# A change to a kernel

A Trainium2 kernel in raw Bass. Each change is traced through the code before it is run; then its result is given, and at the end why.

## The inputs

From the reference program:

~~~python
D_MODEL = 2048
BATCH = 1
SEQ = 512
DEPTH = 1
N_MIXERS = 3
GRID_W = 64
BRANCH_W = D_MODEL
NORM_EPS = 1e-6
POOL_WINDOWS = (2, 4, 8, 16)
N_POOL_GROUPS = 4
POOL_GROUP_DIM = BRANCH_W // N_POOL_GROUPS
GLA_HEADS = 4
GLA_KEY_W = D_MODEL // 2
GLA_VAL_W = BRANCH_W
GLA_DK = GLA_KEY_W // GLA_HEADS
GLA_DV = GLA_VAL_W // GLA_HEADS
GLA_LOWRANK = 16
GLA_TAU = 16.0
GLA_CHUNK = 64
ATTN_HEAD_DIM = 128
ATTN_HEADS = BRANCH_W // ATTN_HEAD_DIM
ATTN_KV_HEADS = 4
ATTN_GROUP = ATTN_HEADS // ATTN_KV_HEADS
ATTN_Q_W = ATTN_HEADS * ATTN_HEAD_DIM
ATTN_KV_W = ATTN_KV_HEADS * ATTN_HEAD_DIM
ATTN_BLOCK = 128
ROPE_AXIS_DIM = ATTN_HEAD_DIM // 2
ROPE_THETA = 10000.0
HEAD_DIM = 64
A_Q_HEADS = 12
A_KV_HEADS = 4
A_GROUP = A_Q_HEADS // A_KV_HEADS
WINDOW = 128
BLOCK = 128
B_HEADS = 12
C_HEADS = 4
C_HEAD_DIM = 128
MEM_TOKENS = 256
N_BRANCHES = 3
A_WIDTH = A_Q_HEADS * HEAD_DIM
A_KV_WIDTH = A_KV_HEADS * HEAD_DIM
B_WIDTH = B_HEADS * HEAD_DIM
C_WIDTH = C_HEADS * C_HEAD_DIM
def setup_inputs(seed=0):
    out = dict(first_inputs(seed))
    for name, value in second_inputs(seed + 1).items():
        if name != "x":
            out[name + "_2"] = value
    return out
def setup_inputs(seed=0):
    import zlib
    import numpy as np
    out = dict(_drawn_inputs(seed))
    spreads = {}
    factors = {'b_mod': 4.053,
     'pool_scale': 2.941,
     'norm_gain_2': 8.0,
     'mem_norm_gain_2': 8.0,
     'q_gain_a_2': 8.0,
     'k_gain_a_2': 8.0,
     'sinks_a_2': 200.0,
     'q_gain_b_2': 8.0,
     'k_gain_b_2': 8.0,
     'q_gain_c_2': 8.0,
     'k_gain_c_2': 8.0}
    for name, (base, spread) in spreads.items():
        noise = np.random.default_rng([zlib.crc32(name.encode()), seed]).standard_normal(out[name].shape)
        drawn = base * np.exp(spread * noise) if base else spread * noise
        out[name] = __import__('jax').numpy.asarray(drawn.astype(out[name].dtype))
    for name, factor in factors.items():
        out[name] = (out[name] * factor).astype(out[name].dtype)
    return out
~~~

## The kernel

This version passes the check below. Parts that the changes do not touch are left out, as marked.

~~~python
from contextlib import ExitStack, contextmanager
import numpy as np
import concourse.bass as bass
from concourse import mybir
F32 = mybir.dt.float32
F32R = mybir.dt.float32r
ACT = mybir.ActivationFunctionType
ALU = mybir.AluOpType
P = 128
D = 2048
T = 512
KT = D // P
# ... lines 13 to 16 left out
ROW = T + 2 * PAD
HEAD = 64
GROUPS = 3
HEADS_A, HEADS_B, HEADS_C = 12, 12, 4
EPS = 1e-6
# ... lines 22 to 71 left out
class At:
# ... lines 73 to 86 left out
    def value(self):
        return self.c if self.i is None else self.i.register * self.k + self.c
    def lowest(self):
        return self.c if self.i is None else self.i.first * self.k + self.c
    def positive(self):
        assert self.i is None or self.lowest() > 0
        return self.lowest() > 0
    def pick(self, size=1):
        return slice(self.c, self.c + size) if self.i is None else bass.ds(self.value(), size)
ONE = 1
def program(nc, stream, wmod, cvec, xT, memT, cols_in, const_in, dist_in, x_store, c_store, mkv_store, sig_store, silu_store, out):
    ctx = ExitStack()
    with ctx:
        def sem(name):
            return ctx.enter_context(nc.semaphore(name))
        KB = 1024
# ... lines 103 to 118 left out
        pw_lo = [sb(f"pw_lo{n}", [P, 8 * P], F32R, at_w + at * KB) for n, at in enumerate((4, 16, 20))]
        x1 = sb("x1", [P, 2, KT, T], F32R, at_x1)
        x2 = sb("x2", [P, 2, KT, T], F32R, at_x2)
        x1_hi, x1_lo = x1[:, 0, :, :], x1[:, 1, :, :]
        x2_hi, x2_lo = x2[:, 0, :, :], x2[:, 1, :, :]
        x3 = sb("x3", [P, KT, T], F32, at_x3)
        s1_0, a11, a12, s3, a22, s2_s4, s1_1, s1_2 = [
            sb(f"factor_{name}", [P, 8 * P], F32, at_x3 + 4 * KB * n) for n, name in
            enumerate(("s1_0", "a11", "a12", "s3", "a22", "s2_s4", "s1_1", "s1_2"))]
        s1 = [s1_0, s1_1, s1_2]
        cat = [at_const]
        def keep(name, shape, dt, size):
            at = cat[0]
            cat[0] += (size + 31) // 32 * 32
            assert cat[0] <= at_scratch
            return sb(name, shape, dt, at)
        ident = keep("ident", [P, P], F32, 512)
        ones = keep("ones", [P, P], F32, 512)
        blocks = keep("blocks", [P, P], F32, 512)
        edges = keep("edges", [P, 4, 2 * PAD], F32, 256)
        slopes = keep("slopes", [P, HEADS_A], F32, 48)
        causal = keep("causal", [P, P], F32, 512)
        cols = keep("cols", [P, NCOLS], F32, 4 * NCOLS)
        mod = keep("mod", [P, 3 * KT], F32, 4 * 3 * KT)
        hn_g = keep("hn_g", [P, KT], F32, 4 * KT)
        g_sq = keep("g_sq", [P, KT], F32, 4 * KT)
        mod_part = keep("mod_part", [P, 4], F32, 16)
        neg_max = keep("neg_max", [P, 8], F32, 32)
        den = keep("den", [P, 8], F32, 32)
        rden = keep("rden", [P, 8], F32, 32)
        sink_exp = keep("sink_exp", [P, 8], F32, 32)
# ... lines 150 to 155 stand in the diff
                return cols[:, a:b]
            return cols[:, (n + a).pick()] if isinstance(n, At) else cols[:, a + n:a + n + 1]
        tmp = sb("tmp", [P, 2, T], F32, at_scratch)
        var = sb("var", [P, T], F32, at_scratch + 4 * KB)
        rs = sb("rs", [P, T], F32, at_scratch + 6 * KB)
        rs_sq = sb("rs_sq", [P, T], F32, at_scratch + 8 * KB)
        urow = sb("urow", [P, ROW], F32, at_scratch + 4 * KB)
        wsum = [sb(f"wsum{n}", [P, ROW], F32, at_scratch + 4 * KB + (n + 1) * 4 * ROW) for n in range(2)]
        at_upper = at_scratch + 4 * KB + 3 * 4 * ROW
        r_x = sb("r_x", [P, T], F32, at_upper)
        sig0 = sb("sig0", [P, T], F32, at_upper)
        turn = [sb("turn0", [P, T], F32, at_scratch + 2 * KB), sb("turn1", [P, T], F32, at_upper)]
        c_rows = sb("c_rows", [P, D], F32, at_upper + 2 * KB)
        sq_a = sb("sq_a", [P, T], F32, at_upper)
        sq_b = sb("sq_b", [P, T], F32, at_scratch + 4 * KB)
        sum_a = sb("sum_a", [P, T], F32, at_scratch + 6 * KB)
        sum_b = sb("sum_b", [P, T], F32, at_scratch + 8 * KB)
        r_one = sb("r_one", [P, T], F32, at_upper + 8 * KB)
        r_both = sb("r_both", [P, T], F32, at_upper + 6 * KB)
        x_in = sb("x_in", [P, 2, T], F32, at_scratch)
        gate_sig = sb("gate_sig", [P, 3, T], F32, at_upper)
        sig_back = [gate_sig, sb("sig_back1", [P, 3, T], F32, at_scratch)]
        part = [sb("part0", [P, T], F32, at_upper + 6 * KB), sb("part1", [P, T], F32, at_scratch + 8 * KB)]
        first_term = sb("first_term", [P, T], F32, at_upper)
        second_sum = sb("second_sum", [P, T], F32, at_scratch)
        fifth_term = sb("fifth_term", [P, T], F32, at_scratch + 8 * KB)
        logits = [sb(f"logits{n}", [P, T], F32, at_upper + 2 * KB * (n + 1)) for n in range(2)]
        x_prime = sb("x_prime", [P, T], F32, at_scratch + 6 * KB)
        x_back = sb("x_back", [P, 2, T], F32, at_upper + 2 * KB)
        result = sb("result", [P, 2, T], F32, at_scratch + 2 * KB)
        at_mod = [at_x2, at_x2 + 8 * KB, at_x2 + 16 * KB, at_x2 + 24 * KB, at_x2 + 48 * KB, at_x2 + 56 * KB,
# ... lines 187 to 218 left out
        bank = [ctx.enter_context(nc.psum_tensor(f"bank{n}", [P, T], F32)) for n in range(8)]
# ... lines 220 to 223 left out
        misc = bank[7]
# ... lines 225 to 237 left out
        var_ready, rs_ready = sem("var_ready"), sem("rs_ready")
# ... lines 239 to 247 left out
        msrc_ready, misc_full, misc_free = sem("msrc_ready"), sem("misc_full"), sem("misc_free")
# ... lines 249 to 285 left out
        from_one = [*acc_free, ctx_free, misc_free, misc_full, pv_done, *result_stored,
# ... lines 287 to 298 left out
        def split_hi(act, t):
            s = t + 3
            act.drain()
            if s.i is None and s.c >= TOTAL:
# ... lines 303 to 312 left out
        def split_lo(dve, t):
            s = t + 3
            dve.drain()
            if s.i is None and s.c >= TOTAL:
# ... lines 317 to 319 left out
            nc.vector.tensor_tensor(w_lo[:, q, :], raw_quarter(s), w_hi[:, q, :].bitcast(F32),
                                    ALU.subtract).then_inc(lo_ready, 1)
        def tile_products(bank_ap, q, k, x_hi, x_lo, kx, start, stop, tokens=T):
            hi, lo = w_hi[:, q, k * P:(k + 1) * P], w_lo[:, q, k * P:(k + 1) * P]
            nc.tensor.matmul(bank_ap[:, :tokens], hi, x_hi[:, kx, :], start=start, stop=False)
            nc.tensor.matmul(bank_ap[:, :tokens], hi, x_lo[:, kx, :], start=False, stop=False)
            return nc.tensor.matmul(bank_ap[:, :tokens], lo, x_hi[:, kx, :], start=False, stop=stop)
        def panel(pe, g, r, x_hi, x_lo, between=None, tokens=T, ready=None):
            pe.wait_ge(acc_free[r.parity()], (r.half() + ONE).value())
            for q in range(4):
                if between and q in between:
                    between[q]()
                if ready is not None:
                    pe.wait_ge(ready, 4 * (q + 1))
                t = g.times(4) + q
                pe.wait_ge(lo_ready, (t + 1).value())
                for k in range(4):
                    mm = tile_products(acc[r.parity()], q, k, x_hi, x_lo, 4 * q + k, q == 0 and k == 0,
                                       q == 3 and k == 3, tokens)
                mm.then_inc(w_used, 1)
        class Factor:
            def __init__(self, l, i=None):
                self.n = At(l, 21, i)
                self.pair = At(l // 7, 3, i)
                self.o, self.j, self.slot = l % 7, l // 7 % 3, l % 3
            def ahead(self, count):
                l = self.n.c + count
                if self.n.i is None and (l >= PRODUCTS + 7 * OUT_PAIRS or self.n.c < PRODUCTS <= l):
                    return None
                return Factor(l, self.n.i)
# ... lines 350 to 358 stand in the diff
            nc.scalar.activation(rs_sq[:, :width], rs[:, :width], ACT.Square).then_inc(rs_ready, 1)
        def rstd_newton(dve, dst, width, m):
            dve.wait_ge(rs_ready, (m + 1).value())
            nc.vector.scalar_tensor_tensor(rs_sq[:, :width], rs_sq[:, :width], -0.5, var[:, :width], ALU.mult, ALU.mult)
            dve.drain()
            nc.vector.scalar_tensor_tensor(dst, rs_sq[:, :width], 1.5, rs[:, :width], ALU.add, ALU.mult)
            dve.drain()
        def tile(x, n):
            return x[:, n.pick(), :].rearrange("p a t -> p (a t)")
        LEN = {"b": [P * (n + 1) for n in range(NB)], "a": [P] + [2 * P] * (NB - 1), "c": [MEM] * NB}
        KEY0 = {"b": [0] * NB, "a": [0] + [P * n for n in range(NB - 1)], "c": [0] * NB}
        OFF = {kind: [sum(LEN[kind][:n]) for n in range(NB)] for kind in LEN}
        def rows_of(kind, slot):
            return slice(0, P) if kind == "c" else slice(HEAD * slot, HEAD * slot + HEAD)
        class Attention:
            def __init__(self, kind, job, keys):
                self.kind, self.job, self.keys = kind, job, keys
                self.heads = 1 if kind == "c" else 2
                self.head = At(job.c + 12, job.k, job.i) if kind == "c" else job.times(2)
                self.done = self.head + self.heads
                self.pairs = 2 * self.heads
                self.base = self.head.times(4)
                self.tile = job + {"a": -6, "b": 6, "c": 0}[kind]
        def block_of(kind, k):
            if kind == "c":
                return 0, k
            return k % 2, NB - 1 - k // 2
        def attend_bank(k):
            return attend[k % 4]
        READS, COPIES = 2, 4
        def together(at, beat, first):
            return [p for p in range(at.pairs) if first + p // 2 * 2 == beat] if at else []
        YZ = [9, 10, *range(9), *range(11, KT)]
        class Window:
            def __init__(self, g, r, first, prev=None, prev_n=None, misc_n=None, rs_n=None, out_n=None,
# ... lines 394 to 398 left out
                self.norms = norms if norms is not None else [] if first == "gate" else [first]
                self.panels = panels
            def norm_at(self, beat, panel_beat):
                n = (beat - panel_beat) // 4
                if (beat - panel_beat) % 4 or not 0 <= n < len(self.norms):
                    return None
                return self.norms[n], self.r + n, self.rs_n + n, None if self.misc_n is None else self.misc_n + ((self.prev == "v") + n)
        def pe_scores(pe, at, p):
# ... lines 407 to 412 left out
            for k in (2 * p, 2 * p + 1):
                slot, n = block_of(at.kind, k)
                rows, width, k0 = rows_of(at.kind, slot), LEN[at.kind][n], KEY0[at.kind][n]
# ... lines 416 to 419 left out
                nc.tensor.matmul(attend_bank(k)[:, :width], q_t[rows, n * P:(n + 1) * P],
                                 k_t[rows, k0:k0 + width], start=True, stop=True).then_inc(score_full, 1)
# ... lines 422 to 433 left out
        def pe_values(pe, at):
            pe.wait_ge(ctx_free, (at.job + ONE).value())
# ... lines 436 to 452 left out
        def pe_squares(pe, source, weights, width, m):
            pe.wait_ge(msrc_ready, (m + 1).value())
            pe.wait_ge(misc_free, (m + ONE).value())
            nc.tensor.matmul(misc[:, :width], weights[:, :], source[:, :width], start=True, stop=True).then_inc(misc_full, 1)
        def pe_split_squares(pe, weights, m):
            pe.wait_ge(msrc_ready, (m + 1).value())
            pe.wait_ge(misc_free, (m + ONE).value())
            nc.tensor.matmul(misc[:, :], weights[:, :], square_hi[:, :], start=True, stop=False)
            nc.tensor.matmul(misc[:, :], weights[:, :], square_lo[:, :], start=False, stop=True).then_inc(misc_full, 1)
        def pe_turn_values(pe, source, width, m):
            pe.wait_ge(msrc_ready, (m + 1).value())
            pe.wait_ge(misc_free, (m + ONE).value())
            for kb in range(width // P):
                mm = nc.tensor.transpose(misc[:, kb * P:(kb + 1) * P], source[:, kb * P:(kb + 1) * P], ident[:, :])
            mm.then_inc(misc_full, 1)
        def pe_window(pe, w):
            at = w.attention
            def before(beat):
# ... lines 471 to 478 left out
                norm = w.norm_at(beat, 6)
                if norm:
                    pe_split_squares(pe, ones_r if norm[0] == "qc" else blocks_r, norm[3])
# ... lines 482 to 487 left out
        def act_exp(act, at, p):
            for k in (2 * p, 2 * p + 1):
# ... lines 490 to 492 left out
                nc.scalar.activation(seg, seg, ACT.Exp, bias=neg_max[:, k:k + 1], scale=-1.0,
                                     accum_out=den[:, k:k + 1]).then_inc(exp_done, 1)
                if at.kind == "a":
                    nc.scalar.activation(sink_exp[:, k:k + 1], neg_max[:, k:k + 1], ACT.Exp,
                                         bias=sink_col[:, slot:slot + 1]).then_inc(sink_done, 1)
        def act_turned(act, at, p):
            if p == 0:
                act.wait_ge(pv_done, (at.head + ONE).value())
            for k in (2 * p, 2 * p + 1):
                slot, n = block_of(at.kind, k)
                act.wait_ge(turned_full, (at.base + (k + 1)).value())
                o, width = OFF[at.kind][n], LEN[at.kind][n]
                nc.scalar.activation(probs_t[:, slot, o:o + width], attend_bank(k)[:, :width], ACT.Copy).then_inc(turned_copied, 1)
        def act_window(act, w):
            at = w.attention
            for s in range(4 * w.panels):
                t = w.t + s
                split_hi(act, t)
                if s == 0 and w.prev == "z":
                    act.wait_ge(z_made, (w.prev_n + 1).value())
                    nc.scalar.activation(z_exp[:, :], z_t[:, :], ACT.Exp, scale=-1.0).then_inc(z_exp_ready, 1)
                if s == 0 and w.extra:
                    w.extra()
                for p in together(at, s, 1):
                    act_exp(act, at, p)
                norm = w.norm_at(s, 4)
                if norm:
                    act.wait_ge(plain_ready, (norm[2] - 7).value())
                    act.wait_ge(misc_full, (norm[3] + ONE).value())
                    nc.scalar.activation(square_hi[:, :], plain[:, :], ACT.Square).then_inc(square_hi_ready, 1)
                if s == 4 and w.first == "gate":
                    act_gate(act, 0, w.out_n)
                if s in (1, 2) and w.first == "gate":
                    nc.scalar.activation(x2_hi[:, YZ[s - 1], :], x3[:, YZ[s - 1], :], ACT.Copy).then_inc(yz_hi, 1)
                for p in together(at, s, 5):
# ... lines 528 to 534 stand in the diff
        def dve_gate(dve, r, t, b):
            dve.wait_ge(w_used, t.value())
            nc.vector.tensor_tensor(gate_sig[:, b, :], acc[r.parity()][:, :], r_both[:, :], ALU.mult).then_inc(gate_made, 1)
            dve.drain().then_inc(acc_free[r.parity()], 1)
        def dve_mask(dve, at, p):
            n = block_of("b", 2 * p)[1]
            for slot in range(2):
                if p == 0:
                    dve.wait_ge(job_loaded[slot], (at.job + 1).times(32 - 16 * slot).value())
                seg = neg_c[:, slot, n * P:(n + 1) * P]
                nc.vector.tensor_tensor(seg, seg, causal[:, :], ALU.add)
        def dve_scores(dve, at, p):
            dve.drain()
            for k in (2 * p, 2 * p + 1):
                slot, n = block_of(at.kind, k)
                width = LEN[at.kind][n]
                dve.wait_ge(score_full, (at.base + (k + 1)).value())
                if at.kind == "a":
                    bias, most = bias_a[:, slot, 2 * P - width:], neg_sink[:, slot:slot + 1]
                else:
                    bias, most = (neg_c[:, slot, :width] if at.kind == "b" else zero_c[:, :]), 3e38
                nc.vector.memset(arrived[:, k:k + 1], 0.0)
                nc.vector.tensor_tensor_reduce(
                    out=probs[:, slot, OFF[at.kind][n]:OFF[at.kind][n] + width], in0=attend_bank(k)[:, :width], in1=bias,
                    scale=-1.0, scalar=most, op0=ALU.add, op1=ALU.min, accum_out=neg_max[:, k:k + 1]).then_inc(score_read, 1)
        def dve_denominator(dve, at, p):
            dve.wait_ge(exp_done, (at.base + (2 * p + 2)).value())
            seg = slice(2 * p, 2 * p + 2)
            if at.kind == "a":
                dve.wait_ge(sink_done, (at.base + (2 * p + 2 - 48)).value())
                nc.vector.tensor_tensor(den[:, seg], den[:, seg], sink_exp[:, seg], ALU.add)
# ... lines 566 to 572 left out
        def norms_end(dve):
            rstd_newton(dve, rs[:, :], T, At(7))
            nc.vector.tensor_tensor(r_both[:, :], rs[:, :], r_one[:, :], ALU.mult)
            dve.drain()
        def forget_sum(dve, step):
# ... lines 578 to 580 left out
            ins = nc.vector.tensor_tensor(b[:HEADS_B, n:], a[:HEADS_B, n:], a[:HEADS_B, :T - n], ALU.add)
# ... lines 582 to 584 left out
        def dve_context(dve, at):
            dve.drain()
            dve.wait_ge(pv_done, (at.done + ONE).value())
# ... lines 588 to 593 left out
        def dve_window(dve, w):
            at = w.attention
            before = acc[(w.r - 1).parity()]
            for s in range(4 * w.panels):
# ... lines 598 to 604 left out
                if s == 0 and w.before is not None:
# ... lines 606 to 608 left out
                if s == 0 and w.prev == "v":
                    dve.wait_ge(w_used, t.value())
                    dve.wait_ge(misc_full, (w.misc_n + ONE).value())
# ... lines 612 to 623 left out
                norm = w.norm_at(s, 4)
                if norm:
                    dve.wait_ge(w_used, t.value())
                    nc.vector.tensor_tensor(plain[:, :], acc[norm[1].parity()][:, :], r_both[:, :], ALU.mult).then_inc(plain_ready, 1)
                    dve.drain().then_inc(acc_free[norm[1].parity()], 1)
                    nc.vector.tensor_tensor(msrc[:, :], plain[:, :], plain[:, :], ALU.mult)
                    dve.drain()
                    dve.wait_ge(square_hi_ready, (norm[2] - 7).value())
                    nc.vector.tensor_tensor(square_lo[:, :], msrc[:, :], square_hi[:, :].bitcast(F32),
                                            ALU.subtract).then_inc(msrc_ready, 1)
                if s == 4 and w.first == "gate":
                    dve_gate(dve, w.r, t, 0)
                if s in (4, 5) and w.first == "gate":
                    yz_low(dve, s - 4)
                if at and 2 <= s < 2 + at.pairs:
                    dve_denominator(dve, at, s - 2)
                if at and at.kind == "b":
                    for p in together(at, s, 0)[:1]:
                        if s > 0:
                            dve.drain()
                        dve_mask(dve, at, p)
                if s == 3 and w.prev == "v":
                    dve.wait_ge(misc_full, (w.misc_n + 1 + ONE).value())
                    nc.vector.tensor_copy(v_n[:, :, :].rearrange("p b d -> p (b d)"), misc[:, :]).then_inc(v_ready, 1)
                    dve.drain().then_inc(misc_free, 1)
                if s == 2 and w.prev == "z":
                    dve.wait_ge(z_exp_ready, (w.prev_n + 1).value())
                    nc.vector.tensor_scalar(z_exp[:, :], z_exp[:, :], 1.0, None, ALU.add)
                    dve.drain()
                if s == 5 and w.biased is not None:
                    for slot in range(2):
                        n = (w.biased - 6).times(2) + slot
                        nc.vector.tensor_scalar(bias_a[:, slot, :], dist_a[:, :], slopes[:, n.pick()], None, ALU.mult)
                        nc.vector.tensor_copy(sink_col[:, slot:slot + 1], col("sinks", n))
                    dve.drain()
                    nc.vector.tensor_scalar(neg_sink[:, :], sink_col[:, :], -1.0, None, ALU.mult)
                if s == 5 and w.prev == "z":
                    nc.vector.reciprocal(z_exp[:, :T // 2], z_exp[:, :T // 2])
                norm = w.norm_at(s, 6)
                if norm:
                    dve.wait_ge(misc_full, (norm[3] + 1 + ONE).value())
                    nc.vector.tensor_scalar(var[:, :], misc[:, :], 1.0 / (P if norm[0] == "qc" else HEAD), EPS,
                                            ALU.mult, ALU.add).then_inc(var_ready, 1)
                    dve.drain().then_inc(misc_free, 1)
                if s == 6 and w.prev == "z":
                    nc.vector.reciprocal(z_exp[:, T // 2:], z_exp[:, T // 2:])
                norm = w.norm_at(s, 7)
                if norm:
                    rstd_newton(dve, rs[:, :], T, norm[2])
                    dst, ready, gain = {"kb": (k_t, k_ready, "kg_b"), "ka": (k_t, k_ready, "kg_a"),
                                        "qb": (q_t, q_ready, "qg_b"), "qa": (q_t, q_ready, "qg_a"),
                                        "qc": (q_t, q_ready, "qg_c")}[norm[0]]
                    nc.vector.scalar_tensor_tensor(dst[:, :], plain[:, :], col(gain), rs[:, :],
                                                   ALU.mult, ALU.mult).then_inc(ready, 1)
                if s == 7 and w.prev == "z":
                    dve.drain()
                    nc.vector.tensor_tensor(z_t[:, :], z_t[:, :], z_exp[:, :], ALU.mult)
            if w.first == "gate":
                dve_context(dve, at)
        def forget_rows(pool, n):
            pool.wait_ge(score_read, (n.times(8) + 1 + ONE).value())
            for slot in range(2):
                row = n.times(2) + slot
                pool.dma_start(neg_c[:, slot, :], c_store[row.pick(), :].to_broadcast([P, T])).then_inc(job_loaded[slot], 16)
        def silu_z(pool, n):
            if n.positive():
                pool.wait_ge(ctx_free, (n + ONE).value())
            else:
                pool.wait_ge(sig_stored[0], 16 * (2 + PAIRS))
                pool.wait_ge(sig_stored[1], 16 * (1 + PAIRS))
            pool.dma_start(z_t[:, :], sig_store[KT + n.parity(), n.half().pick(), :, :].rearrange(
                "a p t -> p (a t)")).then_inc(job_loaded[0], 16)
        def pool_window(pool, w):
            if w.loads is None:
                return
            kind, n = w.loads
            if kind == "b":
                forget_rows(pool, n)
                silu_z(pool, n)
            else:
                pool.wait_ge(pv_done, (n + 24 + ONE).value())
# ... lines 705 to 707 left out
        def windows(eng, run, extra=None):
            gb, rb, ga, ra, gc, rc = (FIRST["b"], RESULT["b"], FIRST["a"], RESULT["a"], FIRST["c"], RESULT["c"])
            def b_job(j, attention):
                run(eng, Window(At(gb + 3 * j.c, 3 * j.k, j.i), At(rb + 3 * j.c, 3 * j.k, j.i),
                                "kb", "v" if attention else None, None, j.times(3) + (7 if attention else 8), j.times(2) + 8,
                                attention=attention, extra=extra if attention is None else None,
# ... lines 714 to 737 left out
            run(eng, Window(At(gc), At(rc), "qc", "z", At(11 - HEADS_B // 2), At(36), At(28), attention=last,
                            before=Attention("a", At(10), At(8)), loads=("c", At(0))))
            for i in range(1, HEADS_C + 1):
                before, last = last, Attention("c", At(11 + i), At(i))
                if i < HEADS_C:
                    run(eng, Window(At(gc + 2 * i), At(rc + 2 * i), "qc", "z", At(11 + i - HEADS_B // 2), At(36 + i), At(28 + i),
# ... lines 744 to 750 left out
        def _(sp):
# ... lines 752 to 758 left out
            def mod_rows(m):
                k = (KT + m if m < KT else m - KT if m < 2 * KT else m) * P
                if MOD_BEFORE[m] is not None:
# ... lines 762 to 809 left out
            def load_factors(pair, which):
                first = pair.i is None and pair.c in (0, PAIRS)
                tiles = KT // 2 if pair.c == PAIRS else 0
                if "a11" in which:
                    if first:
                        sp.wait_ge(t_ready, tiles + 2)
                    else:
                        sp.wait_ge(pw_lo_ready, ((pair - 1).times(7) + 1).value())
                        if pair.i is None:
# ... lines 819 to 838 left out
            def load_s1(pair, j, tile=None):
                if tile is not None:
# ... lines 841 to 904 left out
        def _(pe):
# ... lines 906 to 933 left out
            for j in range(4):
                pe.wait_ge(hs_ready, 4 * (j + 1))
                for o in range(FRONT):
                    if j == 0 and o < 2:
                        pe.wait_ge(acc_free[o], HEADS_C + ONE)
                    if j == 0 and o == 1:
                        mem_later(2 * HEADS_C)
                    if j == 0 and o == 7:
                        pe.wait_ge(misc_free, 2 * HEADS_C + ONE)
# ... lines 943 to 949 left out
            def group(grp, g, r):
                pe.wait_ge(pooled_ready, 4 * grp + 4)
                for q in range(4):
                    n = At(r + q)
                    pe.wait_ge(acc_free[n.parity()], (n.half() + ONE).value())
# ... lines 955 to 960 left out
            for j in range(4):
                pe.wait_ge(h_ready, 4 * (j + 1))
                for o in range(FRONT):
                    if j == 0 and o < 2:
                        pe.wait_ge(acc_free[o], RESULT["gate_a"] // 2 + ONE)
# ... lines 966 to 1017 left out
            pe.wait_ge(score_read, 1 + ONE)
# ... lines 1019 to 1028 left out
            def branches(g, r, ready=None):
                tiles = HEADS_A * HEAD // P, HEADS_B * HEAD // P, HEADS_C
                ends = [sum(tiles[:n + 1]) for n in range(3)]
                for q in range(4):
                    if ready is not None:
                        pe.wait_ge(ready, max(YZ.index(k) for k in range(4 * q, 4 * q + 4)) + 1)
                    pe.wait_ge(lo_ready, (g.times(4) + (q + 1)).value())
                    for k in range(4):
# ... lines 1037 to 1039 left out
                        if first:
                            pe.wait_ge(acc_free[(r + b).parity()], ((r + b).half() + ONE).value())
# ... lines 1042 to 1059 left out
        def _(act):
# ... lines 1061 to 1066 left out
            def memory_squares(p):
                act.wait_ge(mem_loaded[p], 16)
                nc.scalar.activation(mem_squares[:, p, :], mem_raw[:, 4 * p:4 * p + 4, :].rearrange("p k t -> p (k t)"),
                                     ACT.Square).then_inc(mem_square_ready, 1)
            def memory_hi(k):
                nc.scalar.activation(memn_hi[:, k, :], mem_raw[:, k, :], ACT.Copy, scale=col("mem_g", k)).then_inc(memn_hi_ready, 1)
# ... lines 1073 to 1084 left out
            def mem_key_squares(n):
                act.wait_ge(mem_plain_ready, n)
                act.wait_ge(misc_full, n - 1 + ONE)
                nc.scalar.activation(msrc0[:, :], mem_plain[:, (n - 1) % 2, :], ACT.Square).then_inc(msrc_ready, 1)
            def mem_values(n):
                act.wait_ge(misc_full, n + ONE)
                act.wait_ge(mem_out_stored[(n - 1) % 2], 16 * ((n - 1) // 2))
                nc.scalar.activation(mem_out[:, (n - 1) % 2, :], misc[:, :MEM], ACT.Copy).then_inc(mem_v_ready, 1)
                act.drain().then_inc(misc_free, 1)
            def square_of_x(p):
# ... lines 1095 to 1097 left out
                nc.scalar.activation(x_squares[:, p % 4, :],
                                     x3[:, 2 * p:2 * p + 2, :].rearrange("p k t -> p (k t)"),
                                     ACT.Square).then_inc(x_square_ready, 1)
            def scaled_hi(k):
                act.wait_ge(xr_ready, k + 1)
                act.wait_ge(scale_ready, k // 4 + 1)
                nc.scalar.activation(x1_hi[:, k, :], x3[:, k, :], ACT.Copy, scale=mod[:, KT + k:KT + k + 1]).then_inc(hs_hi, 1)
            for n in range(2 * HEADS_C):
                for s in range(4):
# ... lines 1107 to 1111 left out
                    if mem_kind(n) == "k" and s == 3:
                        rstd_guess(act, MEM, At(n))
# ... lines 1114 to 1117 left out
                    if n == 0 and s == 3:
                        rstd_guess(act, MEM, At(0))
                    if n == 5 and s == 3:
                        rstd_guess(act, T, At(5))
# ... lines 1122 to 1154 left out
            def h_high(k):
                act.wait_ge(turn_made, k + 1)
                act.wait_ge(shift_ready, k // 4 + 1)
                nc.scalar.activation(x1_hi[:, k, :], turn[k % 2][:, :], ACT.Identity, bias=mod[:, k:k + 1]).then_inc(h_hi, 1)
            def group_out(n):
                g, r = (FIRST["group_a"], RESULT["group_a"]) if n < 8 else (FIRST["group_b"] - 2, RESULT["group_b"] - 8)
                act.wait_ge(w_used, 4 * g + n + 1)
                nc.scalar.activation(x3[:, n, :], acc[(r + n) % 2][:, :], ACT.Copy, scale=col("pool_scale", n)).then_inc(group_ready, 1)
                act.drain().then_inc(acc_free[(r + n) % 2], 1)
            def gate_sigmoid(n):
                act.wait_ge(w_used, 4 * FIRST["gate_a"] + 3 * FRONT + n + 1 if n < FRONT else 4 * (FIRST["gate_b"] + n - FRONT + 1))
                act.wait_ge(sig_used, n + ONE)
# ... lines 1167 to 1224 left out
            def normed_hi(m):
                act.wait_ge(x1_ready, m + 1)
                nc.scalar.activation(x1_hi[:, m, :], x3[:, m, :], ACT.Copy, scale=hn_g[:, m:m + 1]).then_inc(hn_hi, 1)
            def squares_of_x1(m):
                if m > 1:
                    act.wait_ge(sq_added, m - 1)
                nc.scalar.activation((sq_a, sq_b)[m % 2][:, :], x3[:, m, :], ACT.Square).then_inc(sq_ready, 1)
            def first_block(k):
                act.wait_ge(hn_ready, 2 * k + 1)
                act.wait_ge(x1_stored[k], 32)
                nc.scalar.activation(x3[:, 2 * k, :HALF], x3[:, 2 * k, :HALF], ACT.Copy,
                                     scale=hn_g[:, 2 * k:2 * k + 1]).then_inc(b11_made, 1)
            def two_tiles(x, k):
                return x[:, 2 * k:2 * k + 2, :].rearrange("p a t -> p (a t)")
            def token_sums_hi(k):
# ... lines 1240 to 1243 left out
                nc.scalar.activation(two_tiles(x2_hi, k), two_tiles(x3, k), ACT.Copy, scale=-1.0).then_inc(t_hi, 1)
            def factor_hi(f):
                if f is None:
# ... lines 1247 to 1267 left out
            def sigmoid_of(m, slot, sign=1.0):
                z_row = m.i is None and m.c > 2 * GATE_PAIRS + 2
                act.wait_ge(logits_made, (m + 1).value())
                nc.scalar.activation(logits[slot][:, :], logits[slot][:, :], ACT.Silu if z_row else ACT.Sigmoid,
                                     scale=sign).then_inc(sig_made, 1)
# ... lines 1273 to 1281 left out
            def act_product(l, i=None):
                f = Factor(l, i)
                if f.o == 0 and f.pair.positive() and not (i is None and l == PRODUCTS):
# ... lines 1285 to 1320 left out
            for s in range(16):
# ... lines 1322 to 1328 left out
                if s == 3:
                    rstd_guess(act, T, At(6))
                if s == 4:
                    rstd_guess(act, T, At(7))
# ... lines 1333 to 1339 left out
                if s == 8:
                    act.wait_ge(f_abs, 1)
                    nc.scalar.activation(f_c[:, :], f_b[:, :], ACT.Exp, scale=-1.0)
                    act.drain()
                    nc.scalar.activation(f_c[:, :], f_c[:, :], ACT.Ln, bias=1.0).then_inc(f_ln, 1)
# ... lines 1345 to 1375 left out
            def gated_beat(n, b):
                t = (n.times(4) + (g + b)).times(4)
                for s in range(4):
# ... lines 1379 to 1381 left out
                    if n.i is None and n.c == 0 and b == 2:
                        if s == 0:
                            act.wait_ge(ctx_free, HEADS_A // 2 + HEADS_B // 2 + HEADS_C + ONE)
# ... lines 1385 to 1394 left out
                    if s == 2:
                        y_high(n - 1)
            branch_beat(At(1))
            with steps(act, 0, KT // 2 - 1) as i:
                for n in range(2):
                    branch_beat(At(2 + n, 2, i))
            y_high(At(KT - 1))
            def store_result(n):
                act.wait_ge(result_ready, n + 1)
                act.dma_start(out[n * P:(n + 1) * P, :], result[:, n % 2, :]).then_inc(result_stored[n % 2], 16)
            g = FIRST["out"]
            for s in range(8):
                split_hi(act, At(4 * g + s))
                token_sums_hi(KT // 2 + s)
                if s == 6:
                    act.wait_ge(lo_ready, 4 * PANELS)
                    factor_hi(Factor(PRODUCTS))
                if s == 7:
                    act.wait_ge(w_used, 4 * PANELS - 2)
                    factor_hi(Factor(PRODUCTS + 1))
                    store_result(0)
            act.wait_ge(w_used, 4 * PANELS)
            for l in range(PRODUCTS, PRODUCTS + 7 * OUT_PAIRS):
                act_product(l)
            store_result(KT - 2)
            store_result(KT - 1)
            for n in range(2):
                act.wait_ge(result_stored[n], 16 * KT // 2 + ONE)
        @block.vector
        def _(dve):
# ... lines 1425 to 1430 stand in the diff
                nc.vector.tensor_scalar(col(name), col(name), width ** -0.5, None, ALU.mult)
            dve.drain()
            def variance(source, width, features):
                nc.vector.tensor_scalar(var[:, :width], source, 1.0 / features, EPS, ALU.mult, ALU.add).then_inc(var_ready, 1)
            def mod_column(m):
                slot = MOD_SLOT[m]
                dve.wait_ge(wmod_loaded[slot], 16 * (MOD_NTH[m] + 1))
                nc.vector.memset(arrived[:, slot % 8:slot % 8 + 1], 0.0)
                nc.vector.tensor_tensor_reduce(out=wmod_sb[slot][:, :], in0=wmod_sb[slot][:, :], in1=c_rows[:, :], scale=1.0,
                                               scalar=0.0, op0=ALU.mult, op1=ALU.add,
                                               accum_out=mod_part[:, m % 4:m % 4 + 1]).then_inc(wmod_used, 1)
            def mod_biases(m, count, plus):
                dve.drain()
                at = [KT, 0, 2 * KT][m // KT] + m % KT
                a, b = COLS["b_mod"]
                return nc.vector.scalar_tensor_tensor(mod[:, at:at + count], mod_part[:, m % 4:m % 4 + count], plus,
                                                      cols[:, a + at:a + at + count], ALU.add, ALU.add)
            def memory_high(k):
                nc.vector.tensor_scalar(memn_hi[:, k, :], mem_raw[:, k, :], col("mem_g", k), None, ALU.mult)
            def memory_low(k):
                if k < 8:
                    dve.wait_ge(mem_square_ready, k // 4 + 1)
                else:
                    dve.wait_ge(memn_hi_ready, k - 7)
                nc.vector.scalar_tensor_tensor(memn_lo[:, k, :], mem_raw[:, k, :], col("mem_g", k),
                                               memn_hi[:, k, :].bitcast(F32), ALU.mult, ALU.subtract).then_inc(memn_ready, 1)
            for p in range(2):
                dve.wait_ge(mem_loaded[p], 16)
                for k in range(4 * p, 4 * p + 4):
                    memory_high(k)
# ... lines 1461 to 1469 left out
            def mem_result(n):
                dve.wait_ge(w_used, 4 * n)
                dve.wait_ge(misc_full, max(n - 2, 0) + ONE)
# ... lines 1473 to 1477 left out
            def mem_variance(n):
                dve.wait_ge(misc_full, n + ONE)
                variance(misc[:, :MEM], MEM, P)
                dve.drain().then_inc(misc_free, 1)
            def mem_keys(n):
                rstd_newton(dve, rs[:, :MEM], MEM, At(n))
                if n > 2:
                    dve.wait_ge(mem_out_stored[(n - 1) % 2], 16 * ((n - 1) // 2))
                nc.vector.scalar_tensor_tensor(mem_out[:, (n - 1) % 2, :], mem_plain[:, (n - 1) % 2, :], col("kg_c"),
                                               rs[:, :MEM], ALU.mult, ALU.mult).then_inc(mem_k_ready, 1)
            def add_square_of_x(p):
                dve.wait_ge(x_square_ready, p + 1)
                nc.vector.tensor_tensor(x_squares[:, p % 4 - 1, :], x_squares[:, p % 4 - 1, :], x_squares[:, p % 4, :],
                                        ALU.add).then_inc(x_square_added, 1)
# ... lines 1492 to 1552 left out
            def window_sums(n):
# ... lines 1554 to 1556 left out
                for j in range(level):
                    width = ROW - (1 << (j + 1)) + 1
                    nc.vector.tensor_tensor(wsum[j % 2][:, :width], source[:, :width],
                                            source[:, 1 << j:(1 << j) + width], ALU.add)
# ... lines 1561 to 1579 left out
            def turned(k):
                dve.wait_ge(w_used, 4 * (FIRST["group_a"] - 1) + k // 4 + 1)
                nc.vector.tensor_tensor(turn[k % 2][:, :], x1_hi[:, k, :].bitcast(F32), x1_lo[:, k, :].bitcast(F32),
                                        ALU.add).then_inc(turn_made, 1)
            def h_low(k):
                dve.wait_ge(h_hi, k + 1)
                nc.vector.scalar_tensor_tensor(x1_lo[:, k, :], turn[k % 2][:, :], mod[:, k:k + 1],
                                               x1_hi[:, k, :].bitcast(F32), ALU.add, ALU.subtract).then_inc(h_ready, 1)
# ... lines 1588 to 1659 left out
            def residual(m):
# ... lines 1661 to 1663 left out
                nc.vector.scalar_tensor_tensor(x3[:, m, :], acc[r % 2][:, :], mod[:, 2 * KT + m:2 * KT + m + 1],
                                               x_in[:, m % 2, :], ALU.mult, ALU.add).then_inc(x1_ready, 1)
# ... lines 1666 to 1670 left out
            def sums(m):
# ... lines 1672 to 1677 left out
                else:
                    nc.vector.tensor_tensor(sum_a[:, :], sum_a[:, :], square[:, :], ALU.add)
                    nc.vector.scalar_tensor_tensor(sum_b[:, :], square[:, :], g_sq[:, m:m + 1], sum_b[:, :],
                                                   ALU.mult, ALU.add).then_inc(sq_added, 1)
# ... lines 1682 to 1702 left out
            def factor_lo(f):
                dve.drain()
                if f is None:
# ... lines 1706 to 1710 left out
            def weight_sum(f):
                if f is None:
                    return
                once = (f.pair + 1).times(16).value()
                if f.o == 2:
                    dve.wait_ge(a11_loaded, once)
                    dve.wait_ge(s1_summed, once)
                    nc.vector.tensor_tensor(s2_s4[:, :], s1[f.j][:, :], a11[:, :], ALU.add).then_inc(w_sum_made, 1)
                else:
                    dve.wait_ge(a12_loaded, once)
                    nc.vector.tensor_tensor(s2_s4[:, :], s2_s4[:, :], a12[:, :], ALU.add).then_inc(w_sum_made, 1)
            def added(f, term, copies, source):
                dve.wait_ge(term_copied, (f.pair.times(4) + copies).value())
                nc.vector.tensor_tensor(term[:, :], term[:, :], source[:, :], ALU.add).then_inc(row_read, 1)
            def row_of(f, slot):
                return result[:, slot, :] if f.n.i is None and f.n.c >= PRODUCTS else logits[slot]
            def row_free(f, slot):
                if f.n.i is None and f.n.c >= PRODUCTS:
                    dve.wait_ge(result_stored[slot], 16 * (f.pair.c - PAIRS + 1) + ONE)
                else:
                    dve.wait_ge(sig_stored[slot], (f.pair + (2 - slot)).times(16).value())
            def folded(f, slot, half, term):
                row_free(f, slot)
                nc.vector.tensor_tensor(row_of(f, slot)[:, half], term[:, :HALF], term[:, HALF:], ALU.add)
            def chain_folded(pair, j, into):
                dve.wait_ge(term_copied, pair.times(4).value())
                nc.vector.tensor_tensor(into[:, :HALF], into[:, :HALF], chain[j][:, HALF:], ALU.add).then_inc(row_read, 1)
            def times_r(slot):
                nc.vector.tensor_tensor(logits[slot][:, :], logits[slot][:, :], r_both[:, :], ALU.mult).then_inc(logits_made, 1)
            def with_x(n, half=None):
                half = slice(0, T) if half is None else half
                dve.wait_ge(x_back_loaded[n % 2], 16 * (n // 2 + 1))
                return nc.vector.tensor_tensor(result[:, n % 2, half], x_back[:, n % 2, half], result[:, n % 2, half],
                                               ALU.subtract if n % 2 else ALU.add)
# ... lines 1745 to 1819 left out
            for s in range(16):
# ... lines 1821 to 1829 left out
                if s == 3:
# ... lines 1831 to 1833 left out
                    nc.vector.scalar_tensor_tensor(var[:, :], score[1][:, :], 1.0 / D, r_one[:, :], ALU.mult, ALU.mult)
                    dve.drain().then_inc(score_read, 1)
                    nc.vector.tensor_tensor(var[:, :], var[:, :], r_one[:, :], ALU.mult)
                    dve.drain()
                    nc.vector.tensor_scalar(var[:, :], var[:, :], EPS, None, ALU.add).then_inc(var_ready, 1)
# ... lines 1839 to 1847 left out
                if s == 6:
                    dve.drain()
                    nc.vector.tensor_scalar(f_a[:, :], f_a[:, :], col("b_forget"), None, ALU.add)
# ... lines 1851 to 1885 left out
            def branch(n, b, slot, loaded):
                if loaded is None:
# ... lines 1888 to 1897 left out
                if b == 1:
                    nc.vector.tensor_tensor(part[0][:, :], part[0][:, :], part[1][:, :], ALU.add)
                    dve.drain()
                if b == 2:
                    nc.vector.tensor_tensor(tile(x3, n), part[0][:, :], part[1][:, :], ALU.add).then_inc(y_ready, 1)
# ... lines 1903 to 1933 left out
            def branch_beat(n, slot, loaded, before, k=None):
                for s in range(4):
# ... lines 1936 to 1938 left out
                    if s == 1 and k is not None:
# ... lines 1940 to 1953 left out
            def finish(n):
# ... lines 1955 to 1959 left out
                nc.vector.tensor_tensor(result[:, n, :], acc[r % 2][:, :], back, ALU.add).then_inc(result_ready, 1)
# ... lines 1961 to 1982 left out
        def _(pool):
# ... lines 1984 to 2019 left out
            def sum_s1(pair):
# ... lines 2021 to 2023 left out
                pool.dma_start(s1[pair.c % 3][:, :], block_in_stream(pair, 1, 1), accum_op=ALU.add).then_inc(s1_summed, 16)
            def sum_s3(pair):
                pool.wait_ge(s3_loaded, (pair + 1).times(16).value())
                pool.dma_start(s3[:, :], block_in_stream(pair, 0, 0), accum_op=ALU.add).then_inc(s3_summed, 16)
# ... lines 2028 to 2078 left out
def weight_stream(inputs):
    w_in = inputs["w_in_2"][0]
    sizes = [HEADS_A * HEAD, HEADS_A * HEAD // GROUPS, HEADS_A * HEAD // GROUPS, HEADS_A * HEAD] + \
        [HEADS_B * HEAD] * 4 + [HEADS_B, HEADS_C * P, HEADS_C * P, 3 * D]
    qa, ka, va, za, qb, kb, vb, zb, fb, qc, zc, gates = np.split(w_in, np.cumsum(sizes)[:-1], axis=1)
    order = np.concatenate([np.arange(HEAD * h, HEAD * h + HEAD) for h in a_heads()])
    qa, za = panels(qa[:, order]), panels(za[:, order])
    ka, va = panels(ka), panels(va)
    qb, kb, vb, zb, qc, zc = (panels(w) for w in (qb, kb, vb, zb, qc, zc))
# ... lines 2088 to 2113 left out
    return np.ascontiguousarray(np.concatenate(
        [mem, by_rows(u[:FRONT]), u[FRONT:], *grouped[:2], by_rows(g[:FRONT]), *grouped[2:], g[KT // 2:], pool_out, panels(forget), *(g[1:2] for g in gates),
         mixed(kb, qb, vb), *a, mixed(qc, zc), *(g[:1] for g in gates), branch, w_out[:2], *pairs]))
# ... lines 2117 to 2129 left out
def shape_constants():
# ... lines 2131 to 2136 left out
    full = np.concatenate(
        [np.eye(P), np.ones((P, P)), (p[:, None] // HEAD == p[None, :] // HEAD).astype(float),
# ... lines 2139 to 2167 left out
~~~

## The check

Each version is built for the chip and then run in the instruction-level simulator with its race detector on. The run must end, and the outputs must be finite and agree with the reference within bounds. A version can fail by a data race, a semaphore race, a deadlock, NaN or inf, wrong values, a read of memory that it has not written, or a refusal by the build. The simulator fills memory that was never written with NaN and refuses most reads of bytes that still belong to an earlier tile. The race detector takes semaphore waits and drains, with what follows from them, as order. Queue order serves between TensorE's matmuls and transposes, except in the row-tile case below; on another engine it does not order a compute instruction's write after an earlier compute instruction's read, whatever the distance. It also counts as data races, when nothing orders them, two engines on one PSUM bank and 32-partition quadrant, reads included; two matmuls from different row tiles of one tiling mode into one bank and quadrant; and two Pool instructions in which different Q7 cores both read or both write the same 16 partitions, the cores being counted from each operand's start partition. A wait on an engine's compute instruction covers its earlier compute instructions. Most reads of SBUF or PSUM bytes last written under another tensor's name are refused, padding included.

## Change 1, to the kernel above

~~~diff
--- before.py
+++ after.py
@@ -150,6 +150,7 @@
         sink_col = keep("sink_col", [P, 2], F32, 8)
         neg_sink = keep("neg_sink", [P, 2], F32, 8)
         arrived = keep("arrived", [P, 8], F32, 32)
+        eps = keep("eps", [P, 1], F32, 4)
         def col(name, n=None):
             a, b = COLS[name]
             if n is None:
@@ -350,9 +351,15 @@
         def block_in_stream(pair, row, column):
             return stream[(pair.times(2) + (PANELS + row)).pick(), :, column * 8 * P:(column + 1) * 8 * P].rearrange(
                 "a p n -> p (a n)")
-        def rstd_guess(act, width, m):
-            act.wait_ge(var_ready, (m + 1).value())
-            nc.scalar.activation(rs[:, :width], var[:, :width], ACT.Ln)
+        def rstd_guess(act, width, m, straight=None):
+            if straight is not None:
+                done, features = straight
+                act.wait_ge(misc_full, (done + 1 + ONE).value())
+                act.wait_ge(var_ready, m.value())
+                nc.scalar.activation(rs[:, :width], misc[:, :width], ACT.Ln, scale=1.0 / features, bias=eps[:, :])
+            else:
+                act.wait_ge(var_ready, (m + 1).value())
+                nc.scalar.activation(rs[:, :width], var[:, :width], ACT.Ln)
             act.drain()
             nc.scalar.activation(rs[:, :width], rs[:, :width], ACT.Exp, scale=-0.5)
             act.drain()
@@ -528,7 +535,7 @@
                     act_turned(act, at, p)
                 norm = w.norm_at(s, 6)
                 if norm:
-                    rstd_guess(act, T, norm[2])
+                    rstd_guess(act, T, norm[2], (norm[3], P if norm[0] == "qc" else HEAD))
         def act_gate(act, b, n):
             act.wait_ge(gate_made, (n.times(3) + (b + 1)).value())
             nc.scalar.activation(gate_sig[:, b, :], gate_sig[:, b, :], ACT.Sigmoid).then_inc(gsig_ready, 1)
@@ -1425,6 +1432,7 @@
             for one in from_one:
                 dve.drain().then_inc(one, 1)
             dve.wait_ge(cols_loaded, 16)
+            nc.vector.memset(eps[:, :], EPS)
             nc.vector.tensor_tensor(hn_g[:, :], col("final_g"), col("norm_g"), ALU.mult)
             nc.vector.tensor_tensor(g_sq[:, :], col("final_g"), col("final_g"), ALU.mult)
             for name, width in (("qg_a", HEAD), ("qg_b", HEAD), ("qg_c", P)):
~~~

### Trace

1. The diff, hunk by hunk.
- Hunk 1 adds `eps = keep("eps", [P, 1], F32, 4)`, a new fp32 SBUF column in the constants area, between `at_const` and `at_scratch`.
- Hunk 2 gives `rstd_guess` a parameter `straight`. On that path ScalarE waits on `misc_full >= done + 2` and `var_ready >= m`, then computes `Ln` from `misc` (PSUM `bank[7]`) with `scale=1.0 / features` and `bias=eps[:, :]` into `rs`. It touches `misc`, `rs`, `eps`, `misc_full` and `var_ready`.
- Hunk 3 makes `act_window` at `norm_at(s, 6)` call that path with `m = norm[2]`, `done = norm[3]` and `features = P` or `HEAD`.
- Hunk 4 adds `nc.vector.memset(eps[:, :], EPS)` in the VectorE prologue.

2. Space for `eps`. `keep` rounds 4 bytes up to 32: `cat[0] += (size + 31) // 32 * 32`. It is the last printed `keep`, so no earlier printed constant moves. The values of `at_const` and `at_scratch` are left out, so `assert cat[0] <= at_scratch` cannot be summed.

3. Operand legality. The Trainium skill, page "PSUM — Partial Sum Buffer", lists ScalarE as able to read PSUM in any dtype. The output `rs` is fp32 SBUF. The bias is a `[P, 1]` fp32 SBUF pointer, a form that ACTIVATE accepts. The operands are legal.

4. Arithmetic. ACTIVATE computes `func(scale * in + bias)`, here `Ln(misc / features + EPS)`. The VectorE line is `tensor_scalar(var, misc, 1.0 / (P if norm[0] == "qc" else HEAD), EPS, ALU.mult, ALU.add)`. The divisor matches, 128 for "qc" and 64 otherwise. The Newton step still uses `var`, which VectorE writes before `dve.drain().then_inc(misc_free, 1)` and reads a beat later in `rstd_newton`. The values agree if the reads of `misc` are sound.

5. Is `eps` written before its first read? The memset is followed in the prologue by `dve.drain()` after the gain scaling. ScalarE reads `eps` only after `act.wait_ge(var_ready, m.value())`. `var_ready` is incremented by VectorE instructions issued after that drain, and the first window has `m = 8`. That wait closes the question. The VectorE neighbours of the memset write `hn_g` and `g_sq`, which are different bytes.

6. What the dropped wait meant. Count `var_ready`. The non-window calls are `rstd_guess` with m = 0 to 7 (`At(0)`, `At(n)`, `At(5)`, `At(6)`, `At(7)`), each waiting for `m + 1`. So norm number m has its `var` written by increment number m + 1. In the first window, `b_job` passes `rs_n = j.times(2) + 8`, so for j = 0 the first norm has m = 8. The old wait `var_ready >= 9` meant that VectorE had finished reading `misc` for this very norm. The new wait `var_ready >= 8` is met by `tensor_scalar(var, var, EPS, ...).then_inc(var_ready, 1)` of norm 7, before the windows start. It says nothing about norm 8.

7. The first norm, with numbers. For j = 0 without attention, `prev` is None and `misc_n = 8`. `norm_at` returns `norm[3] = 8 + 0 + 0 = 8`.
- TensorE, `pe_split_squares(pe, ..., 8)`, waits on `msrc_ready >= 9` and `misc_free >= 9`, writes `misc[:, :]` with two matmuls and increments `misc_full` on the second. The count starts at 1 through `from_one`, so use number 8 brings it to 10.
- VectorE at s = 6 has `dve.wait_ge(misc_full, (norm[3] + 1 + ONE).value())`, which is 10, then reads `misc[:, :]` into `var`.
- ScalarE at s = 6 has `act.wait_ge(misc_full, (done + 1 + ONE).value())`, also 10, then `var_ready >= 8`, then reads `misc[:, :512]`.
Both readers are ordered after the TensorE write by the same value 10, so the read after write is closed.

8. Are the two readers ordered against each other? Both cover all 128 partitions of `bank[7]`, so all four quadrants.
- ScalarE after VectorE would need `var_ready >= 9` or another VectorE signal issued after the `var` line. ScalarE's earlier waits in this window include `plain_ready` at s = 4, signalled by VectorE at its s = 4, `misc_full >= 9` at s = 4, and those inside `split_hi`, partly left out. `split_hi` at beat 6 prepares tile t + 3 and precedes the `Ln`. TensorE issues the squares in `before(6)`, so tile use signals that ScalarE can need at beat 6 come from earlier beats and do not follow VectorE's read at s = 6.
- VectorE after ScalarE would need a ScalarE signal after the `Ln`. The first is `rs_ready`, which VectorE waits for in `rstd_newton` at s = 7, after its own read of `misc`. `square_hi_ready` comes from s = 4.
No printed line orders them. The same increment of `misc_full` releases both engines together. The Trainium skill, page "PSUM — Partial Sum Buffer", states that a ScalarE read and a VectorE read on one bank and quadrant collide, raising an error and returning wrong data. The check counts this pairing as a data race, reads included.

9. Middle and last norms. In the first window n = 1, if present at s = 10, gives m = 9 and `norm[3] = 9`. ScalarE waits on `misc_full >= 11` and `var_ready >= 9`, which is norm 8's increment, while this norm's is the tenth. For the "qc" window with `At(36), At(28)`, ScalarE waits on `misc_full >= 38` and `var_ready >= 28`, and VectorE reads on `misc_full >= 38` and raises `var_ready` to 29. Every window norm repeats the conflict.

10. A second exposure, write after read. For a window norm `misc_free` is still incremented by VectorE alone, right after its read. The next TensorE write to `misc` waits on `misc_free` and `msrc_ready`. For a following norm, `msrc_ready` comes from VectorE at a later beat, after `rstd_newton` waited on `rs_ready`, which covers the `Ln`. That case is closed. For `pe_turn_values` the producer of `msrc_ready` is partly left out, and this is not decided here.

11. The write of `rs` by the `Ln`. The previous reader is VectorE's `scalar_tensor_tensor(dst, plain, col(gain), rs)` at the earlier norm's beat 7. VectorE then overwrites `plain` and signals `plain_ready` for the new norm, which ScalarE waits for at s = 4. A wait on an engine's compute instruction covers its earlier compute instructions, so that read is ordered before the `Ln`. For norm 8 the reader in `norms_end` produces `r_both`, which the `plain` line uses afterwards, so the same wait applies.

12. Deadlock. `misc_full >= 10` needs `msrc_ready >= 9`, which needs `square_hi_ready` from ScalarE at s = 4, before s = 6. `var_ready >= m` is weaker than the old wait. Both new waits can be met, so no cycle forms.

13. Weighing. Legality, values, `eps` initialisation, `rs` and liveness close. The fault of step 8 rests on printed lines and is present on every schedule: ScalarE and VectorE read `bank[7]` with nothing ordering them, first at norm 8 in the first window. The 32 extra bytes of step 2 are only a small possible refusal. The forecast is a PSUM bank conflict reported as a data race.

Verdict before the run: it fails with a data race (chance of passing: 4 in 100).

### Result

The version failed with a data race.

~~~text
PsumBankConflict: PSUM bank conflict (core 0): DVE READ(bank7) and the earlier Activation READ(bank7) both use PSUM bank 7, partitions 0-31, and nothing orders them: the earlier instruction is Activation instruction #821 and engine DVE is only synchronized with Activation instructions through #820.
Prior Instruction I-11175 : ACT Activation wait:S[var_ready]>=8 out=[dt.float32@rs_90_set:[[512, 128], [1, 512]]] in=[dt.float32@bank7_set:[[512, 128], [1, 512]], dt.float32@eps_87_set:[[1, 128], [1, 1]], 0.015625, 0] func=ActivationFunctionType.Ln 
Current Instruction I-15626 : DVE TensorScalarPtr wait:S[misc_full]>=10 out=[dt.float32@var_89_set:[[512, 128], [1, 512]]] in=[dt.float32@bank7_set:[[512, 128], [1, 512]], 0.015625, 0.000001] op0=AluOpType.mult reverse0=False op1=AluOpType.add reverse1=False apply_transpose=False is_tensor_scalar_addr=False is_scalar_tensor_tensor=False is_tensor_tensor_scan=False negate_second_output=False  update:S[var_ready]++1
~~~

## Trying a fix

Step 8 found it: DVE's `var` line (`misc_full` >= 10) is ordered only through Activation #820, while #821 is the `Ln` (`var_ready` >= 8) on `bank7`. A repair can order the reads; making DVE wait for `rs_ready` keeps the early `Ln` and also holds `misc_free` behind it.

~~~diff
--- before.py
+++ after.py
@@ -670,4 +670,5 @@
                 if norm:
                     dve.wait_ge(misc_full, (norm[3] + 1 + ONE).value())
+                    dve.wait_ge(rs_ready, (norm[2] + 1).value())
                     nc.vector.tensor_scalar(var[:, :], misc[:, :], 1.0 / (P if norm[0] == "qc" else HEAD), EPS,
                                             ALU.mult, ALU.add).then_inc(var_ready, 1)
~~~

Norm 8 raises `rs_ready` to 9 on the `Square`, after its `Ln`, so DVE's read follows it; the `misc_free` increment then covers both reads. ScalarE needs only `var_ready` >= 8, so no cycle shows, and `together` gives no attention work at beat 6. The remaining risk is an earlier `Ln` write of `rs`, or a left-out VectorE use of its bytes after beat 4, that the first conflict hid. That risk looks small. Chance of passing: 87 in 100.

The patched version passed the check.

The run confirms that the `rs_ready` wait before VectorE's read closes the bank conflict, with `eps` kept; it was not run on a chip. It cures the fault and keeps the early `Ln`, but gives up overlap: VectorE's read and `misc_free` also wait for `Exp` and `Square`, where a signal on the `Ln` would do. "No attention work at beat 6" holds for the printed `together` calls; others are left out.

## Why change 1 failed

Two engines may not use one PSUM bank and quadrant unordered, reads against reads included. The rule stands in the check and in the Trainium skill, page "PSUM — Partial Sum Buffer". That page reports an error status and wrong read data, so a chip would be at fault whenever the reads overlap (not run). Before the change VectorE alone read `misc` for a window norm, and ScalarE read `var`, the scaled and biased value that VectorE had made from it in SBUF.

The trace in hindsight. Step 8 decided it, with the counts of steps 6 and 7.

The first run settles step 2: the build accepted `eps`. It also settles the left-out waits of `split_hi` in step 8: they do not order the readers. Step 7 assumed `prev` is None in a partly left-out call; the value 10 fits that but does not prove it, since `prev` of "v" with `misc_n` of 7 also gives `norm[3]` = 8. Step 11 relied on the check's rule that a wait covers earlier instructions; the patched version passed with the same early write of `rs`.

The write after read left open in step 10, `pe_turn_values` against the `Ln`, was not run to a finding. The patched version closes it: VectorE increments `misc_free` after its `rs_ready` wait, which follows the `Ln`.

To carry over. When a change lets a second engine read a PSUM bank directly instead of an SBUF copy, list every engine that reads the bank before its next write. Where two of them touch the same quadrant, check that waits order the two reads against each other; being released by the same "full" value does not. Check also that the next write is ordered after every reader, by the "free" signal or by another wait.
